# A change to a kernel

A Trainium2 kernel in Tile. Each change is traced through the code before it is run; then its result is given, and at the end why.

## The inputs

From the reference program:

~~~python
D_MODEL = 1024
BATCH = 1
SEQ = 1024
DEPTH = 1
CHUNK = 64
RET_HEADS = 4
RET_QK_DIM = 256
RET_V_DIM = 256
RET_QK = RET_HEADS * RET_QK_DIM
RET_V = RET_HEADS * RET_V_DIM
POOL_WINDOWS = (2, 4, 8, 16)
POOL_GROUPS = 4
POOL_GROUP_DIM = 256
POOL_WIDTH = POOL_GROUPS * POOL_GROUP_DIM
N_BRANCH = 2
IN_WIDTH = 2 * RET_QK + 2 * RET_V + POOL_WIDTH + N_BRANCH * D_MODEL
D_FF = 2816
ROPE_BASE = 10000.0
NORM_EPS = 1e-6
FFN_RES_WEIGHT = 0.5
kernel_name = "hybrid_retention_pool_macaron"
_drawn_inputs = setup_inputs
def setup_inputs(seed: int = 0) -> dict:
    key = jax.random.key(seed)
    ks = jax.random.split(key, 20)
    f32 = jnp.float32
    def nrm(k, shape, fan_in):
        return jax.random.normal(k, shape, f32) * (fan_in ** -0.5)
    def gain(k, shape):
        return 1.0 + 0.02 * jax.random.normal(k, shape, f32)
    return {
        "x": jax.random.normal(ks[0], (BATCH, SEQ, D_MODEL), f32),
        "norm_ffn1": gain(ks[1], (DEPTH, D_MODEL)),
        "ffn1_w_in": nrm(ks[2], (DEPTH, D_MODEL, 2 * D_FF), D_MODEL),
        "ffn1_w_out": nrm(ks[3], (DEPTH, D_FF, D_MODEL), D_FF),
        "norm_mix": gain(ks[4], (DEPTH, D_MODEL)),
        "w_in": nrm(ks[5], (DEPTH, D_MODEL, IN_WIDTH), D_MODEL),
        "gate_bias": 0.02 * jax.random.normal(ks[6], (DEPTH, N_BRANCH, D_MODEL), f32),
        "pool_w": nrm(ks[7], (DEPTH, POOL_GROUPS, POOL_GROUP_DIM, POOL_GROUP_DIM), POOL_GROUP_DIM),
        "pool_scale": gain(ks[8], (DEPTH, POOL_WIDTH)),
        "w_ret_up": nrm(ks[9], (DEPTH, RET_V, D_MODEL), RET_V),
        "w_pool_up": nrm(ks[10], (DEPTH, POOL_WIDTH, D_MODEL), POOL_WIDTH),
        "w_out": nrm(ks[11], (DEPTH, D_MODEL, D_MODEL), D_MODEL),
        "norm_ffn2": gain(ks[12], (DEPTH, D_MODEL)),
        "ffn2_w_in": nrm(ks[13], (DEPTH, D_MODEL, 2 * D_FF), D_MODEL),
        "ffn2_w_out": nrm(ks[14], (DEPTH, D_FF, D_MODEL), D_FF),
        "norm_final": gain(ks[15], (D_MODEL,)),
    }
def setup_inputs(seed=0):
    import zlib
    import numpy as np
    out = dict(_drawn_inputs(seed))
    spreads = {}
    factors = {'norm_ffn1': 5.562,
     'norm_mix': 3.919,
     'gate_bias': 8.0,
     'pool_scale': 20.9,
     'norm_ffn2': 21.38,
     'norm_final': 8.187}
    for name, (base, spread) in spreads.items():
        noise = np.random.default_rng([zlib.crc32(name.encode()), seed]).standard_normal(out[name].shape)
        drawn = base * np.exp(spread * noise) if base else spread * noise
        out[name] = __import__('jax').numpy.asarray(drawn.astype(out[name].dtype))
    for name, factor in factors.items():
        out[name] = (out[name] * factor).astype(out[name].dtype)
    return out
~~~

## The kernel

This version passes the check below. Parts that the changes do not touch are left out, as marked.

~~~python
from collections import deque
from contextlib import ExitStack, nullcontext
from itertools import chain
import numpy as np
import concourse.bass as bass
from concourse import mybir
from concourse._compat import with_exitstack
F32 = mybir.dt.float32
F32R = mybir.dt.float32r
BF16 = mybir.dt.bfloat16
AF = mybir.ActivationFunctionType
ALU = mybir.AluOpType
ADD, SUB, MUL = ALU.add, ALU.subtract, ALU.mult
P = 128
S = 1024
D = 1024
KT = D // P
H = S // 2
# ... lines 19 to 22 left out
HD = 256
CHUNK = 64
EPS = 1e-6
V_FFN1, V_MIX, V_FFN2, V_FINAL, V_SCALE, V_B0, V_B1, V_ONE = (i * KT for i in range(8))
NV = 8 * KT
C_ID, C_ONE, C_CNT, C_VDEC, C_DSQ, C_DEC = 0, P, 2 * P, 2 * P + 64, 2 * P + 96, 2 * P + 128
NC = 2 * P + 160
N_PS, N_SUM = 6, 2
N_MV, N_T4, N_RAW, N_WT, N_TL, N_C2 = 28, 9, 5, 3, 3, 6
# ... lines 32 to 35 left out
ORDER = [(o[0], int(o[1])) for o in
         "q0 k0 q1 t0 p0 t1 p1 t2 p2 t3 p3 t4 k1 t5 q2 t6 k2 t7 q3 g0 k3 g1 g2 g3".split()]
class Flow:
    def __init__(self):
        self.back, self.rate = deque(), 2
# ... lines 41 to 55 left out
    def until(self, ready):
        while not ready():
            self.back.popleft()()
    def add(self, *work):
        self.back.extend(work)
@with_exitstack
def block_kernel(ctx: ExitStack, tc, x, x_tok, vecs, f1_in, f1_out, w_in, w_v, pool_w, w_ret, w_pool, w_o,
# ... lines 63 to 65 left out
    tt = nc.vector.tensor_tensor
    stt = nc.vector.scalar_tensor_tensor
    act = nc.scalar.activation
    copy = nc.scalar.copy
    soon = tc.high_priority
    flow = Flow()
    cp = ctx.enter_context(tc.tile_pool(name="cp", bufs=1))
    sb = ctx.enter_context(tc.tile_pool(name="sb", bufs=1))
    ps = ctx.enter_context(tc.tile_pool(name="ps", bufs=N_PS, space=bass.MemoryType.PSUM))
    dr = ctx.enter_context(tc.tile_pool(name="dr", bufs=1, space=bass.MemoryType.DRAM))
    def mv(name):
        return sb.tile([P, 2, H], F32R, tag="mv", bufs=N_MV, name=name)
    def tl2(name):
        return sb.tile([P, 2, H], F32R, tag="tl", bufs=N_TL, name=name)
    def wt(name):
        return sb.tile([P, 2, 8, P], F32R, tag="wt", bufs=N_WT, name=name)
    def raw(name):
        return sb.tile([P, S], F32, tag="raw", bufs=N_RAW, name=name)
    def tl(name):
        return sb.tile([P, S], F32, tag="tl", bufs=N_TL, name=name)
    def t4(name):
        return sb.tile([P, S], F32, tag="t4", bufs=N_T4, name=name)
    def c2(name):
        return sb.tile([P, H], F32, tag="c2", bufs=N_C2, name=name)
    def bank(name):
        return ps.tile([P, H], F32, tag="ps", name=name)
    def sum_bank(name):
        return ps.tile([P, H], F32, tag="sum", bufs=N_SUM, name=name)
# ... lines 94 to 97 left out
    def half(t, j):
        return t[:, j * H : (j + 1) * H]
    def flat(w, j, n, at=0):
        return w[:, j, at : at + n].rearrange("p a b -> p (a b)")
    def split(hi, lo, src):
        copy(hi, src)
        tt(lo, src, hi.bitcast(F32), SUB)
    def split_scaled(hi, lo, src, by):
        act(hi, src, AF.Copy, scale=by)
# ... lines 107 to 111 left out
    def weights(src, name):
        w = wt(name)
        n = src.shape[-1] // P
        split(flat(w, 0, n), flat(w, 1, n), src)
        return w
    def mm3(dst, w, m, start, stop):
        mm(dst, w[0], m[0], start=start, stop=False, skip_group_check=True)
        mm(dst, w[0], m[1], start=False, stop=False, skip_group_check=True)
        mm(dst, w[1], m[0], start=False, stop=stop, skip_group_check=True)
    def parts(m, at=slice(None)):
        return m[:, 0, at], m[:, 1, at]
# ... lines 123 to 139 left out
    def inverse_root(sums, n, name, by=None):
        m = sums.shape[-1]
        def st(k):
            return sb.tile([P, 8], F32, tag="st", bufs=10, name=f"{name}{k}")[:, :m]
# ... lines 144 to 154 left out
        r = sb.tile([P, 8], F32, tag="rt", bufs=3, name=f"{name}r")[:, :m]
        tt(r, r1, t, MUL)
        if by is not None:
            tt(r, r, by[1], MUL)
        return r
    def token_sums(ssq, tiles, name):
        sums = bank(f"{name}sum")
        for k, j in enumerate(tiles):
# ... lines 163 to 165 left out
    def spread(r, name):
        n = r.shape[-1]
        b = bank(f"{name}b")[:, : n * P]
        dg = c2(f"{name}dg")[:, : n * P]
# ... lines 170 to 173 left out
    def spread_by_dma(r, name, dst):
        n = r.shape[-1]
        b = bank(f"{name}turned")[:n, :P]
        nc.tensor.transpose(b, r, ident)
        rows = c2(f"{name}rows")[:n, :P]
        copy(rows, b)
        line = dr.tile([n, P], F32, tag=f"{name}line", name=f"{name}line")
        load(line, rows)
        load(dst, line.rearrange("j p -> (j p)").unsqueeze(0).to_broadcast([P, n * P]))
    class Norm:
        def __init__(self, name):
            self.name, self.ssq, self.seen = name, None, set()
        def square(self, mt, tokens, src):
            if self.ssq is None:
                self.ssq = t4(f"{self.name}ssq")
            dst = self.ssq[:, tokens]
            if tokens.start not in self.seen:
                act(dst, src, AF.Square)
                self.seen.update(range(tokens.start, tokens.stop, HD))
            else:
                q = c2(f"{self.name}q{mt}_{tokens.start}")[:, : tokens.stop - tokens.start]
# ... lines 195 to 206 stand in the diff
                load(self.keep[mt][:, tokens], src)
            self.square(mt, tokens, src)
        def put(self, n, i, src, by=None):
            m = mv(f"{self.name}{n}{i}")
            if by is None:
                split(m[:, 0], m[:, 1], src)
            else:
                split_scaled(m[:, 0], m[:, 1], src, by)
            self.M[n, i] = m
        def g(self, mt, v=None):
            v = vec if v is None else v
            return v[:, self.gain + mt : self.gain + mt + 1]
# ... lines 219 to 222 left out
        def r22(self, i):
            R22 = self.tiles[i + 4, 1]
            act(R22, R22, AF.Copy, scale=self.g(i + 4))
        def t2(self, i):
            R11, R12, R22 = self.tiles[i, 0], self.tiles[i, 1], self.tiles[i + 4, 1]
            t1 = self.t1s[i] = c2(f"{self.name}t1{i}")
            tt(t1, R12, R11, SUB)
            stt(R11, t1, self.g(i, neg), R22, MUL, ADD)
            self.put("T2", i, R11)
        def t1(self, i):
            self.put("T1", i, self.t1s.pop(i), self.g(i))
        def t3(self, i):
            R12, R22 = self.tiles[i, 1], self.tiles[i + 4, 1]
            stt(R12, R12, self.g(i, neg), R22, MUL, ADD)
            self.put("T3", i, R12)
        def r21(self, i):
# ... lines 239 to 279 stand in the diff
            self.put("T4", i, R21)
        def work(self, *steps):
            for f in steps:
                for i in range(4):
                    flow.add(lambda f=f, i=i: f(i))
        def stats(self, sums=None):
            def go():
                r = inverse_root(sums if sums is not None else token_sums(self.ssq, range(8), self.name), D, self.name)
                self.r_tok = r
                rb = t4(f"{self.name}rb")
                spread_by_dma(r, self.name, rb)
                self.rb = rb
            flow.add(go)
        def operand(self, n, i):
            flow.until(lambda: (n, i) in self.M)
            return self.M[n, i]
        def rms(self):
            flow.until(lambda: self.rb is not None)
            return self.rb
    def none():
        pass
    def strassen(nx, src, outs, order, inner=False, ready=None):
        t, G = {}, [{} for _ in outs]
        width = len(outs) * H
        tag = outs[0][0]
        def fresh(n):
            return raw(f"{tag}{n}")[:, :width]
        def blocks():
            needs = {0: ("L11",), 1: ("L21", "L22"), 2: ("L21", "L22"), 3: ("L21", "L22"), 4: ("L12",), 5: ("L12",), 6: ("L22",)}
            for name in dict.fromkeys(name for n in order for name in needs[n]):
                t[name] = fresh(name)
                load(t[name], src[("L11", "L21", "L22", "L12").index(name)])
        def sums():
            if "S1" in t:
                return
            t["S1"] = fresh("S1")
            tt(t["S1"], t["L21"], t["L22"], ADD)
            t["S3"] = t.pop("L21")
            tt(t["S3"], t["L11"], t["S3"], SUB)
        def s2():
            if "S2" not in t:
                t["S2"] = t.pop("L11")
                tt(t["S2"], t["S1"], t["S2"], SUB)
        def s4():
            s2()
            t["S4"] = t["S2"]
            tt(t["S4"], t["L12"], t["S4"], SUB)
        def prep(n, make=None):
            def go():
                if ready is not None:
                    if n in ready:
                        two = [sb.tile([P, S], F32R, tag="raw", bufs=N_RAW, name=f"{tag}w{n}{j}") for j in range(2)]
                        t["w", n] = two
                        for j in range(2):
# ... lines 334 to 338 left out
                if make:
                    make()
                if n == "S2":
                    s2()
                t["w", n] = weights(t[n], f"{tag}w{n}")
            return go
        def prod(z, dst, w, m, start, stop):
            for i in range(4):
                k = 4 * z + i
# ... lines 348 to 355 stand in the diff
            g["a"] = bank(f"{name}a")
            prod(z, "a", "L11", "R11", True, False)
            g["b"] = sum_bank(f"{name}b")
            with soon():
                copy(g["b"], g["a"])
# ... lines 361 to 367 stand in the diff
                    outs[z][1]((1, 1), G[z]["b"], G[z]["p7"])
        def b5(z):
            prod(z, "b", "S1", "T1", False, False)
            G[z]["b5"] = True
            fourth(z)
        def b7(z):
# ... lines 374 to 385 stand in the diff
            ended(z)
        def b3(z):
            prod(z, "b", "S4", "R22", False, True)
            second(z)
        def b4(z):
            prod(z, "e", "L22", "T4", False, True)
            with soon():
                outs[z][1]((1, 0), G[z]["e"], G[z]["v"])
            ended(z)
        def ended(z):
            G[z]["ends"] = G[z].get("ends", 0) + 1
# ... lines 397 to 441 stand in the diff
            if ready is not None:
                return prep("L11")()
            blocks()
# ... lines 445 to 451 stand in the diff
        for k, p in enumerate(made):
            order = first if k == 0 else final if p is made[-1] else middle
            by = p(order, 0 < nx.within <= k)
# ... lines 455 to 464 stand in the diff
    def plain(M, nk, src, name, evac):
        t = {}
        for q in range(0, nk, 4):
            def prep(q=q):
                if q == 0:
                    r = raw(f"{name}raw")
                    load(r[:, : nk * P], src)
                    t["w"] = weights(r[:, : nk * P], f"{name}w")
            def body(q=q):
                if q == 0:
                    t["dst"] = [bank(f"{name}d{j}") for j in range(2)]
                for i in range(4):
                    w = parts(t["w"], q + i)
                    m = [parts(M(q + i)[j]) for j in range(2)]
                    first, final = q + i == 0, q + i == nk - 1
                    for j in range(2):
                        mm(t["dst"][j], w[0], m[j][0], start=first, stop=False)
                        mm(t["dst"][j], w[0], m[j][1], start=False, stop=False)
                    for j in range(2):
                        mm(t["dst"][j], w[1], m[j][0], start=False, stop=final)
                if q + 4 == nk:
                    evac(t["dst"])
            yield prep, body
    def ffn_in(nx, w, ops, name, start=None):
        R, T, B, T4 = ops
# ... lines 490 to 501 stand in the diff
                    tt(dst, in0, half(nx.rb, j), MUL)
                    return
                else:
                    copy(dst, in0)
                if tile == 0:
                    flow.add(lambda: tt(dst, dst, half(nx.rms(), j), MUL))
            def end():
                gate, up = gate_up
                def swish():
                    act(gate, gate, AF.Silu)
                flow.add(lambda: tt(up, up, nx.rms(), MUL), swish, lambda: tt(up, gate, up, MUL))
                hid[g] = up
                k = g % FH
                if g < FH:
                    return
# ... lines 517 to 523 stand in the diff
                def w2():
                    tt(R12, R22, half(e["n"], 0), SUB)
                    load(R[k], lo)
                    load(T[k], hi)
                def w3():
                    tt(e["m"], R21, R12, SUB)
# ... lines 530 to 536 stand in the diff
            return lambda *how: strassen(nx, [w[row, n, :, at] for n in range(4)], [group(g) for g in groups], *how)
        if not start:
            return in_turn(nx, (made(k, gs) for k, gs in enumerate(SWIGLU)))
        (g, other), *rest = SWIGLU_FIRST
# ... lines 541 to 547 stand in the diff
                if j == 0:
                    if i == 0:
                        w[o] = wt(f"{name}w{o}")
                    split(flat(w[o], 0, 4, 4 * i), flat(w[o], 1, 4, 4 * i), blocks[2 * o + i])
            def body():
                if i == 0:
                    t[o] = bank(f"{name}{o}{j}")
                for k in range(4):
                    mm3(t[o], parts(w[o], 4 * i + k), parts(nx.operand(("R11", "R12", "R21", "R22")[2 * i + j], k)),
                        i == 0 and k == 0, i == 1 and k == 3)
                if i == 1:
                    evac((o, j), t[o], None)
                    if (o, j) == (1, 1):
                        end()
            return prep, body
        return [step(o, i, j) for j in range(2) for i in range(2) for o in range(2)]
    ops_done = {}
    def ffn_out(ops, ready, w, res, name, sink, end, final=None, beside=iter(())):
        R, T, B, T4 = ops
# ... lines 567 to 581 left out
        def kept(store, k):
            store[k] = sb.tile([P, S], F32, tag="mv", bufs=N_MV, name=f"{name}s{len(store)}_{k}")[:, : wide(k)]
            return store[k]
        W = {}
        def weights_of(n, k, make):
# ... lines 587 to 596 left out
        def w2(k):
            L12 = block(3, k)
            tt(S2[k], L12, S2[k], SUB)
            return L12
        def p1(k):
# ... lines 602 to 610 left out
        def p6(k):
# ... lines 612 to 617 left out
        def p2(k):
# ... lines 619 to 622 left out
        def p7(k):
            return weights_of("p7", k, lambda: S3[k]), half(t["r"], 1)
        def p5(k):
            return weights_of("p5", k, lambda: S1[k]), both("T1", k, lambda z: B[z][:, :H])
        def p3(k):
            return weights_of("p3", k, lambda: S2[k]), both("R22", k, lambda z: T[z][:, H:])
        def p4(k):
            return weights_of("p4", k, lambda: block(2, k)), both("T4", k, lambda z: T4[z])
        bk = {}
        def step(n, f, k, where, start, after):
            o = {}
            def prep():
                o["w"], X = f(k)
                o["m"] = operand(X, f"{name}{n}m{k}")
            def body():
                if start and k == 0:
                    for i in range(4):
                        bk[where, i] = (sum_bank if where == "b" and i < N_SUM else bank)(f"{name}{n}{where}{i}")
                for i in range(4):
                    mm3(bk[where, i], parts(o["w"][0], o["w"][1] + i), parts(o["m"]), start and k == 0, k == FH - 1)
                    if k == FH - 1:
                        after(i)
                if (n, k) in BESIDE:
                    flow.add(*(f for _, f in zip(range(1), beside)))
            return prep, body
        def at(mt, tokens):
# ... lines 649 to 664 left out
        def onto(mt, j, where, i, last=True):
# ... lines 666 to 700 left out
        flow.rate = 1
# ... lines 702 to 704 left out
        flow.rate = 2
# ... lines 706 to 717 left out
        def near(k):
            def prep():
                l = both("L22", k, lambda z: w[2, z])
                r = both("T4", k, lambda z: T4[z])
                L[k], X[k] = (operand(v, f"{name}p4{n}{k}") for v, n in ((l, "w"), (r, "m")))
            def body():
                flow.rate = 1
                for i in range(4):
                    mm3(bk["b", i][:, :HD], parts(L[k], slice(i * P, (i + 1) * P)), parts(X[k], slice(0, HD)), False,
                        k == FH - 1)
                    if k == FH - 1:
                        q = at(i + 4, slice(0, HD))
                        with soon():
                            stt(q, bk["b", i][:, :HD], 0.5, q, MUL, ADD)
                        flow.add(lambda i=i, q=q: sink(i + 4, slice(0, HD), q))
                        if i == 3:
                            end(1, acc)
                if k in turns:
                    mt, z = turns[k]
                    final.turn(mt, z, [at(mt + i, slice(HD + z * P, HD + (z + 1) * P)) for i in range(4)])
            return prep, body
        turns = {2: (0, 0), 3: (0, 1), 5: (4, 0), 6: (4, 1)}
        banks = {}
        def far(z, ks):
            def body():
                flow.rate = 4
                if z not in banks:
                    banks[z] = sum_bank(f"{name}far{z}")
                for k in ks:
                    x = parts(X[k], slice(HD + z * P, HD + (z + 1) * P))
                    for n, (i, j) in enumerate(((0, 0), (0, 1), (1, 0))):
                        mm(banks[z], x[i], L[k][:, j], start=k == 0 and n == 0, stop=k == FH - 1 and n == 2,
                           skip_group_check=True)
                if k == FH - 1:
                    final.rows(z, banks[z])
            return none, body
        for k in range(FH):
            yield near(k)
# ... lines 756 to 762 stand in the diff
    def quarters(j, mts):
        for mt in mts:
            first.tiles[mt, j] = half(xt[mt], j)
            load(first.tiles[mt, j], x[mt, :, j * H : (j + 1) * H])
    load(lead[0], f1_in[0, 0, :, :H])
    quarters(0, range(4))
    load(lead[2], f1_in[0, 1, :, :H])
    load(lead[1], f1_in[0, 3, :, :H])
# ... lines 771 to 775 left out
    first.work(first.r11, first.r21, first.r12, first.r22, first.p22, first.t2, first.t1, first.t3, first.t4_)
    x_sums = sb.tile([P, 8], F32, tag="ss", bufs=2, name="x_sums")
# ... lines 778 to 781 left out
    for t in range(8):
        flow.add(lambda t=t: x_square(t))
    first.stats(x_sums)
    ops1 = spill("r", FH), spill("t", FH), spill("b", FH), spill("m", FH, H)
    h1, h2 = spill("h1", KT), spill("h2", KT)
# ... lines 787 to 789 left out
    def ffn1():
        for n, step in enumerate(ffn_in(first, f1_in, ops1, "a", lead)):
            flow.rate = 1 if n < 40 else 2
            yield step
        yield from ffn_out(ops1, ops_done["a"], f1_out, x, "b", mix.quarter, end1,
                           beside=forms_of_o)
    mix = Next("n2", V_MIX, h1)
    def end_of(nx):
        def end(part, acc):
            if part == 0:
                nx.work(nx.r11, nx.r22, nx.t2, nx.t1, nx.t3, nx.p22)
# ... lines 801 to 813 left out
    def project(kind, n):
# ... lines 815 to 817 left out
        def evac(which, in0, in1):
            if not pair:
                pair.extend((t4(f"{name}A"), t4(f"{name}B")))
            tile, j = which
            dst = half(pair[tile], j)
            if in1 is None:
                if scaled:
                    tt(dst, in0, half(mix.rms(), j), MUL)
                else:
                    copy(dst, in0)
                return
            tt(dst, in0, in1, ADD)
            if scaled:
                tt(dst, dst, half(mix.rms(), j), MUL)
# ... lines 832 to 848 left out
        def keep(dst):
# ... lines 850 to 857 left out
        def gate(i):
# ... lines 859 to 863 left out
        def window(i):
            win = 2 << n
# ... lines 866 to 882 left out
        def end():
# ... lines 884 to 891 left out
    def values(order, inner):
        L11, L21, L22, L12 = range(4)
        raws, w, b, U = {}, {}, {}, {}
# ... lines 895 to 898 left out
        def p1(h):
            raws["a", h] = block(L11, h)
            return raws["a", h]
        def p2(h):
            return block(L12, h)
        def p6(h):
# ... lines 905 to 909 left out
        def p5(h):
            return raws.pop(("S1", h))
        def p3(h):
# ... lines 913 to 917 left out
        def p7(h):
# ... lines 919 to 921 left out
        def p4(h):
# ... lines 923 to 936 left out
        def keep(o, j, key, t):
# ... lines 938 to 951 left out
        def onto(dst, where, src, *out):
            def go(t):
                tt(of(dst, t), b[where][t], of(src, t), ADD)
                if out:
                    flow.add(lambda: keep(*out, dst, t))
            return go
        def product(name, form, where, start, after):
            def prep(h):
                w[name, h] = weights(name(h), f"vw{len(w)}")
            def body(h):
                if start and h == 0:
                    b[where] = [bank(f"v{where}{t}") for t in range(4)]
                for t in range(4):
                    for k in range(2):
                        x = parts(mix.operand(form, 2 * h + k), slice(t * P, (t + 1) * P))
                        wk = [flat(w[name, h], j, 4, 4 * k) for j in range(2)]
                        dst = b[where][t]
                        mm(dst, x[0], wk[0], start=start and h == 0 and k == 0, stop=False, skip_group_check=True)
                        mm(dst, x[0], wk[1], start=False, stop=False, skip_group_check=True)
                        mm(dst, x[1], wk[0], start=False, stop=h == 1 and k == 1, skip_group_check=True)
                    if h == 1:
                        with soon():
                            after(t)
# ... lines 975 to 986 left out
        made = [pair(n) for n in range(len(ORDER) // 2)]
# ... lines 988 to 993 left out
        flow.rate = 2
    M = {}
    def pool(n):
        Mg, w = {}, []
        def prep():
            await_stored(f"p{n}")
            for i in range(2):
                r = t4(f"pl{n}{i}")
                load(r, pooled[2 * n + i])
                Mg[i] = [operand(half(r, j), f"pl{n}{i}{j}") for j in range(2)]
            r = c2(f"pw{n}")
            load(r, pool_w[n])
            w.append(weights(r, f"pw{n}"))
        def body():
            for i in range(2):
                mt = 2 * n + i
                dst = [bank(f"px{mt}{j}") for j in range(2)]
                for kt in range(2):
                    for j in range(2):
                        mm3(dst[j], parts(w[0], 2 * kt + i), parts(Mg[kt][j]), kt == 0, kt == 1)
                M[mt] = []
                for j in range(2):
                    m = mv(f"po{mt}{j}")
                    with soon():
                        split_scaled(m[:, 0], m[:, 1], dst[j], vec[:, V_SCALE + mt : V_SCALE + mt + 1])
                    M[mt].append(m)
# ... lines 1020 to 1022 left out
            def evac(dst, mt=mt):
                gt = raw(f"pg{mt}")
                await_stored(f"t{(KT + mt) // 2}")
                load(gt, gates[KT + mt])
                for j in range(2):
                    tt(half(gt, j), dst[j], half(gt, j), MUL)
                load(pm[mt], gt)
            yield from plain(M.get, KT, w_pool[mt], f"pu{mt}", evac)
    def fillers():
        for n, (prep, body) in enumerate(pools):
# ... lines 1033 to 1039 left out
    class Unit:
        def __init__(self, h, nh):
            self.h, self.nh, self.name = h, nh, f"{h}{nh}"
            self.st = None
# ... lines 1044 to 1054 left out
                self.dec = sb.tile([P, H], F32, tag="dec", bufs=1, name=f"dec{self.h}")
# ... lines 1056 to 1087 left out
            self.sa = sb.tile([P, 2, H], F32R, tag="t4", bufs=N_T4, name=f"sma{self.name}")
            self.sb = sb.tile([P, 2, HD], F32R, tag="c2", bufs=N_C2, name=f"smb{self.name}")
# ... lines 1090 to 1134 left out
                state = sb.tile([P, 2, H], F32R, tag="t4", bufs=N_T4, name=f"state{self.name}{z}")
# ... lines 1136 to 1145 left out
        def first(self, before):
# ... lines 1147 to 1151 left out
        def second(self):
            self.state = self.span(1, self.state, self.states)
            if self.nh == 1:
                r = inverse_root(self.ss, HD, f"ir{self.h}", (head(C_DSQ, self.h), head(C_DEC, self.h)))
                for nh in range(2):
                    for t in range(4):
                        sl = self.O[nh][:, t * HD : (t + 1) * HD]
                        act(sl, sl, AF.Copy, scale=col(r, 4 * nh + t))
# ... lines 1160 to 1176 left out
    def out_weights(k):
# ... lines 1178 to 1183 left out
        def keep(n, r):
            hi = sb.tile([P, S], F32R, tag="raw", bufs=N_RAW, name=f"oh{k}{n}")
            lo = r
            if n in ("S1", "S2"):
                lo = raw(f"ol{k}{n}")
# ... lines 1189 to 1201 left out
        def s4():
            tt(t["S"], block(3), t["S"], SUB)
            keep("S4", t["S"])
# ... lines 1205 to 1222 left out
    def retention():
# ... lines 1224 to 1229 left out
        def first(n):
            if n + 1 < len(units):
                after = units[n + 1]
# ... lines 1233 to 1244 left out
        for n, u in enumerate(units):
            yield none, lambda n=n: first(n)
# ... lines 1247 to 1255 left out
            if n + 1 < len(units):
                yield none, lambda n=n: turned(n + 1)
# ... lines 1258 to 1264 left out
    def group(i):
        pair, G, done = [], {}, []
        name = f"ru{i}"
        order = [(1, 1), (0, 0), (0, 1), (1, 0)] if i < 2 else [(0, 0), (1, 1), (1, 0), (0, 1)]
        def gate(which):
# ... lines 1270 to 1274 left out
        def evac(which, in0, in1):
# ... lines 1276 to 1290 left out
            done.append(which)
            forms = {(0, 0): [mg.r11], (1, 1): [mg.p22], (1, 0): [mg.r21]}.get(which, [])
            if which != (1, 0) and len({(0, 0), (0, 1), (1, 1)}.intersection(done)) == 3:
                forms += [mg.t2, mg.t3, mg.t1]
            if len(done) == 4:
                forms += [mg.t4_]
            flow.add(*(lambda f=f: f(i) for f in forms))
        return name, evac, none
    def output(i):
        pair = []
        name = f"wo{i}"
        def begun():
            if not pair:
                pair.extend(t4(f"{name}{z}") for z in range(2))
                for z in range(2):
                    load(pair[z], h1[i + 4 * z])
        def evac(which, in0, in1):
            begun()
            z, j = which
            mt, dst = i + 4 * z, half(pair[z], j)
            tt(dst, in0, dst, ADD)
            if in1 is not None:
                flow.add(lambda: tt(dst, dst, in1, ADD))
            flow.add(lambda: ffn2.quarter(mt, slice(j * H, (j + 1) * H), dst))
            if (z, j) == (0, 0):
                flow.add(lambda: ffn2.r11(i))
            if (z, j) == (1, 1):
                flow.add(lambda: ffn2.r22(i))
            if (z, j) == (0, 1):
                flow.add(lambda: ffn2.t2(i), lambda: ffn2.t1(i))
        def end():
            if i == 3:
                ffn2.work(ffn2.t3)
                ffn2.stats()
                ffn2.work(ffn2.r21, ffn2.p22, ffn2.t4_)
        return name, evac, end
    def merge():
        flow.rate = 4
        yield from in_turn(up, (lambda *how, n=n: strassen(up, [w_ret[n, k] for k in range(4)], [group(2 * n), group(2 * n + 1)], *how)
# ... lines 1330 to 1336 stand in the diff
        def __init__(self, name):
            super().__init__(name)
            self.O, self.before, self.sums, self.late = {}, {}, {}, []
        def quarter(self, mt, tokens, src):
            self.square(mt, tokens, src)
            act(src, src, AF.Copy, scale=fin_gain[:, mt : mt + 1])
        def tile(self, name):
            return sb.tile([P, S], F32, tag="mv", bufs=N_MV, name=f"{self.name}{name}")
        def small(self, name):
            return sb.tile([P, 8], F32, tag="st", bufs=10, name=f"{self.name}{name}")[:, :1]
        def turn(self, first, z, tiles):
            if not self.O:
                self.gain = self.tile("gain")
                load(self.gain, gain_row.to_broadcast([P, D]))
                self.O.update((z, self.tile(f"o{z}")) for z in range(2))
            b = bank(f"{self.name}turn{first}{z}")
            for i, t in enumerate(tiles):
                nc.tensor.transpose(b[:, i * P : (i + 1) * P], t, ident)
            if first:
                self.before[z] = c2(f"{self.name}before{z}")
                copy(self.before[z], b)
                return
            junk = c2(f"{self.name}junk{z}")
            s = self.sums[z] = sb.tile([P, 8], F32, tag="far", bufs=2, name=f"far{z}")
            act(junk, b, AF.Square, accum_out=col(s, 0))
            stt(half(self.O[z], 0), b, -0.5, half(self.gain, 0), MUL, MUL)
            nc.vector.tensor_scalar(col(s, 2), col(s, 0), 1.0 / D, EPS, MUL, ADD)
        def rows(self, z, b):
            o, s, h = self.O[z], self.sums[z], c2(f"{self.name}h{z}")
            junk = c2(f"{self.name}junkb{z}")
            with soon():
                stt(h, b, 0.5, self.before[z], MUL, ADD)
                act(junk, h, AF.Square, accum_out=col(s, 1))
                stt(half(o, 1), h, -0.5, half(self.gain, 1), MUL, MUL)
# ... lines 1371 to 1376 left out
        def root(self, sums, name, plus=None):
            m = sums.shape[-1]
            def st(k):
                return sb.tile([P, 8], F32, tag="st", bufs=10, name=f"{name}{k}")[:, :m]
# ... lines 1381 to 1389 left out
        def end(self, part, acc):
            tokens = (slice(H, S), slice(0, HD))[part]
            name, j, at = f"fin{part}", tokens.start // H, {}
# ... lines 1393 to 1409 left out
    def second():
        for n, step in enumerate(ffn_in(ffn2, f2_in, ops2, "c")):
            flow.rate = 1 if n < 14 else 2
            yield step
# ... lines 1414 to 1416 left out
def tables():
# ... lines 1418 to 1425 left out
    same, later = c // CHUNK == m // CHUNK, c // CHUNK > m // CHUNK
# ... lines 1427 to 1431 left out
    for w in range(4):
        at = C_CNT + 16 * w
        consts[:, at : at + 16] = 1.0 / np.minimum(np.arange(16) + 1.0, 2.0 * 2**w)
    n = np.arange(P)[:, None] + P * np.arange(8)[None, :] - H
    for h, g in enumerate(lg):
        at = 8 * h
# ... lines 1438 to 1441 left out
def lay_out(i):
# ... lines 1443 to 1445 left out
    def quads(w, groups):
        t = tiles(w).reshape(-1, P, 2, H)
        at = ((0, 0), (1, 0), (1, 1), (0, 1))
        return np.stack([np.stack([np.concatenate([t[g[o], :, i] for g in groups[n : n + 2]], axis=1) for o, i in at])
                         for n in range(0, len(groups), 2)])
    def columns(w):
        t = w.reshape(2, 2, 2, P, 2, H)
        at = ((0, 0), (1, 0), (1, 1), (0, 1))
        return np.stack([t[i, :, :, :, o].transpose(0, 2, 1, 3).reshape(2, P, S) for o, i in at])
    def halves(w):
# ... lines 1456 to 1458 left out
    first = {"q": 0, "k": KT, "g": 3 * KT, "p": 4 * KT, "t": 5 * KT}
# ... lines 1460 to 1483 left out
def kernel(**inputs):
# ... lines 1485 to 1489 left out
    args = [nc.dram_tensor(f"in_{n}", a.shape, F32, kind="ExternalInput").ap() for n, a in arrays.items()]
    args.append(nc.dram_tensor("out_0", (KT, P, S), F32, kind="ExternalOutput").ap())
# ... lines 1492 to 1498 left out
~~~

## The check

Each version is built for the chip and then run in the instruction-level simulator with its race detector on. The run must end, and the outputs must be finite and agree with the reference within bounds. A version can fail by a data race, a semaphore race, a deadlock, NaN or inf, wrong values, a read of memory that it has not written, or a refusal by the build. The simulator fills memory that was never written with NaN and refuses most reads of bytes that still belong to an earlier tile. Tile gives a tile its slot at its first write; tiles of one tag take their slots in the order in which the code first writes them, while other ready work may be reordered; a deadlock over slots is found when the kernel is built.

## Change 1, to the kernel above

~~~diff
--- before.py
+++ after.py
@@ -195,12 +195,11 @@
                 act(q, src, AF.Square)
                 tt(dst, dst, q, ADD)
     class Next(Norm):
-        def __init__(self, name, gain, keep=None, within=2):
+        def __init__(self, name, gain, keep=None, within=2, deep=("R22",)):
             super().__init__(name)
-            self.within = within
+            self.within, self.deep = within, deep
             self.gain, self.keep = gain, keep
             self.M, self.tiles, self.t1s, self.rb = {}, {}, {}, None
-            self.raws = {}
         def quarter(self, mt, tokens, src):
             self.tiles[mt, tokens.start // H] = src
             if self.keep is not None:
@@ -239,41 +238,33 @@
             self.put("R21", i, self.tiles[i + 4, 0], self.g(i + 4))
         def p22(self, i):
             self.put("R22", i, self.tiles[i + 4, 1])
-        def inner(self, n):
+        def inner(self, which, n):
             near, far = slice(0, HD), slice(HD, H)
-            R = [self.M["R22", i] for i in range(4)]
+            R = [self.M[which, i] for i in range(4)]
             at = {"x11": (0, near), "x12": (0, far), "x21": (2, near), "x22": (2, far), "t3": (0, far)}
-            form = lambda x: [(R[at[x][0] + z], at[x][1]) for z in range(2)]
-            def less(d, a, b):
-                tt(d, a[0], b[0], SUB)
-                q = c2(f"{self.name}less{len(self.raws)}")[:, :HD]
-                tt(q, a[1], b[1], SUB)
-                tt(d, d, q, ADD)
-            def less_whole(d, a, t):
-                tt(d, a[0], t, SUB)
-                tt(d, d, a[1], ADD)
-            def part(x, z):
-                m, sl = form(x)[z]
-                return tuple(v.bitcast(F32) for v in parts(m, sl))
-            halves = near, far
+            blocks = lambda x: [parts(R[at[x][0] + z], at[x][1]) for z in range(2)]
+            form = lambda x: self.M["in", which, x] if x[0] == "t" and x != "t3" else blocks(x)
+            x, a, b = (("t1", "x12", "x11"), ("t2", "x22", "t1"), ("t4", "x21", "t2"), ("t3", "x22", "x12"))[n]
             if n == 0:
-                for x in ("x11", "x21", "x22"):
-                    self.M["in", x] = form(x)
-            name, make = (("t1", lambda d, z: less(d, part("x12", z), part("x11", z))),
-                          ("t2", lambda d, z: less_whole(d, part("x22", z), self.raws["t1"][:, halves[z]])),
-                          ("t4", lambda d, z: less_whole(d, part("x21", z), self.raws["t2"][:, halves[z]])),
-                          ("t3", lambda d, z: less(d, part("x22", z), part("x12", z))))[n]
-            t = self.raws[name] = c2(f"{self.name}{name}")
-            for z in range(2):
-                make(t[:, halves[z]], z)
-            if name == "t3":
-                for z, (m, sl) in enumerate(form("t3")):
-                    split(*parts(m, sl), t[:, halves[z]])
-                self.M["in", "t3"] = form("t3")
+                for y in ("x11", "x21", "x22"):
+                    self.M["in", which, y] = blocks(y)
+            if x == "t3":
+                made = blocks(x)
+            elif which == "R22":
+                m = tl2(f"{self.name}{which}{x}")
+                made = [parts(m, near), parts(m, far)]
             else:
-                m = tl2(f"{self.name}{name}")
-                split(m[:, 0], m[:, 1], t)
-                self.M["in", name] = [(m, near), (m, far)]
+                m = [sb.tile([P, H], F32R, tag="c2", bufs=N_C2, name=f"{self.name}{which}{x}{j}") for j in range(2)]
+                made = [tuple(v[:, t] for v in m) for t in (near, far)]
+            for (hi, lo), p, q in zip(made, form(a), form(b)):
+                d = lo.bitcast(F32)
+                (p0, p1), (q0, q1) = (tuple(v.bitcast(F32) for v in f) for f in (p, q))
+                tt(d, p1, q1, SUB)
+                tt(d, d, p0, ADD)
+                tt(d, d, q0, SUB)
+                copy(hi, d)
+                tt(lo, d, hi.bitcast(F32), SUB)
+            self.M["in", which, x] = made
         def t4_(self, i):
             R21, T2 = self.tiles[i + 4, 0], self.tiles[i, 0]
             stt(R21, R21, self.g(i + 4), T2, MUL, SUB)
@@ -348,8 +339,8 @@
                 two = t["w", w]
                 two = [v[:, k * P : (k + 1) * P] for v in two] if isinstance(two, list) else parts(two, k)
                 mm3(G[z][dst], two, parts(nx.operand(m, i)), start and i == 0, stop and i == 3)
-        def u(z, n):
-            G[z][n] = c2(f"{outs[z][0]}{n}")
+        def u(z, n, which=None):
+            G[z][n] = outs[z][3](which) if len(outs[z]) > 3 else c2(f"{outs[z][0]}{n}")
             return G[z][n]
         def b1(z):
             g, name = G[z], outs[z][0]
@@ -361,7 +352,7 @@
         def b6(z):
             prod(z, "b", "S2", "T2", False, False)
             with soon():
-                copy(u(z, "v"), G[z]["b"])
+                copy(u(z, "v", (1, 0)), G[z]["b"])
         def fourth(z):
             if "b5" in G[z] and "p7" in G[z]:
                 with soon():
@@ -374,12 +365,11 @@
             G[z]["e"] = bank(f"{outs[z][0]}e")
             prod(z, "e", "S3", "T3", True, False)
             with soon():
-                copy(u(z, "p7"), G[z]["e"])
+                copy(u(z, "p7", (1, 1)), G[z]["e"])
             fourth(z)
         def b2(z):
             prod(z, "a", "L12", "R21", False, True)
-            with soon():
-                outs[z][1]((0, 0), G[z]["a"], None)
+            top(z)
         def second(z, extra=None):
             with soon():
                 outs[z][1]((0, 1), G[z]["b"], extra)
@@ -397,45 +387,51 @@
             if G[z]["ends"] == 2:
                 outs[z][2]()
         near, far = slice(0, HD), slice(HD, H)
-        def prep_inner():
-            s4()
-            a = t["S4"]
-            o = t["L12"] if ("w", "L12") in t else fresh("in")
-            a0, a1, b0, b1 = (a[:, n * HD : (n + 1) * HD] for n in range(4))
-            d0, d1, e0, e1 = (o[:, n * HD : (n + 1) * HD] for n in range(4))
-            tt(d0, b0, b1, ADD)
-            tt(d1, d0, a0, SUB)
-            tt(e0, a0, b0, SUB)
-            tt(e1, a1, d1, SUB)
-            wa, wo = weights(a, f"{tag}wS4"), weights(o, f"{tag}win")
-            t["in"] = {"p1": (wa, 0), "p2": (wa, 2), "p4": (wa, 6), "p5": (wo, 0), "p6": (wo, 2), "p7": (wo, 4),
-                       "p3": (wo, 6)}
-        def small(dst, n, x, start):
-            w, k = t["in"][n]
-            flow.until(lambda: ("in", x) in nx.M)
-            for z, (m, at) in enumerate(nx.M["in", x]):
-                mm3(dst, parts(w, k + z), parts(m, at), start and z == 0, z == 1)
-        def body_inner():
-            x, y = bank(f"{tag}x")[:, near], bank(f"{tag}y")[:, near]
-            ea, eb = c2(f"{tag}ea"), c2(f"{tag}eb")
-            A, B = G[0]["b"], G[1]["b"]
-            small(x, "p1", "x11", True)
+        def prep_inner(n, form):
+            def go():
+                s4()
+                a = t[n]
+                w = weights(a, f"{tag}w{n}")
+                a0, a1, b0, b1 = (a[:, n * HD : (n + 1) * HD] for n in range(4))
+                tt(b1, b0, b1, ADD)
+                tt(b0, a0, b0, SUB)
+                tt(a0, b1, a0, SUB)
+                tt(a1, a1, a0, SUB)
+                o = weights(a, f"{tag}w{n}in")
+                t["in", form] = {"p1": (w, 0), "p2": (w, 2), "p4": (w, 6), "p5": (o, 6), "p6": (o, 0), "p7": (o, 4),
+                                 "p3": (o, 2)}
+            return go
+        def body_inner(form, onto, which, after):
+            def small(dst, n, x, start):
+                w, k = t["in", form][n]
+                flow.until(lambda: ("in", form, x) in nx.M)
+                for z, m in enumerate(nx.M["in", form, x]):
+                    mm3(dst, parts(w, k + z), m, start and z == 0, z == 1)
+            def body():
+                x, y = bank(f"{tag}x{form}")[:, near], bank(f"{tag}y{form}")[:, near]
+                ea, eb = (u(z, f"{'ab'[z]}{form}", which) for z in range(2))
+                A, B = (G[z][onto] for z in range(2))
+                small(x, "p1", "x11", True)
+                with soon():
+                    copy(ea[:, near], x)
+                small(A[:, near], "p2", "x21", False)
+                small(y, "p5", "t1", True)
+                small(x, "p6", "t2", False)
+                with soon():
+                    copy(ea[:, far], x)
+                    tt(ea[:, far], y, ea[:, far], ADD)
+                small(A[:, far], "p3", "x22", False)
+                small(B[:, near], "p4", "t4", False)
+                after(0, ea)
+                small(x, "p7", "t3", False)
+                with soon():
+                    copy(eb[:, near], x)
+                    tt(eb[:, far], y, eb[:, near], ADD)
+                after(1, eb)
+            return body
+        def top(z, extra=None):
             with soon():
-                copy(ea[:, near], x)
-            small(A[:, near], "p2", "x21", False)
-            small(y, "p5", "t1", True)
-            small(x, "p6", "t2", False)
-            with soon():
-                copy(ea[:, far], x)
-                tt(ea[:, far], y, ea[:, far], ADD)
-            small(A[:, far], "p3", "x22", False)
-            small(B[:, near], "p4", "t4", False)
-            second(0, ea)
-            small(x, "p7", "t3", False)
-            with soon():
-                copy(eb[:, near], x)
-                tt(eb[:, far], y, eb[:, near], ADD)
-            second(1, eb)
+                outs[z][1]((0, 0), G[z]["a"], extra)
         def steps(f, body):
             return [(none if z else f, lambda z=z: body(z)) for z in range(len(outs))]
         def first_prep():
@@ -445,7 +441,11 @@
             t["w", "L11"] = weights(t["L11"], f"{tag}wL11")
         by = [steps(first_prep, b1), steps(prep("S2", sums), b6), steps(prep("S1", sums), b5),
               steps(prep("S3", sums), b7), steps(prep("L12"), b2), None, steps(prep("L22"), b4)]
-        by[5] = [(prep_inner, body_inner)] if inner else steps(prep("S4", s4), b3)
+        by[5] = steps(prep("S4", s4), b3)
+        if inner and "R22" in nx.deep:
+            by[5] = [(prep_inner("S4", "R22"), body_inner("R22", "b", (0, 1), second))]
+        if inner and "R21" in nx.deep:
+            by[4] = [(prep_inner("L12", "R21"), body_inner("R21", "a", (0, 0), top))]
         return by
     def in_turn(nx, made, first=range(7), middle=(0, 3, 1, 4, 2, 5, 6), final=(0, 1, 3, 2, 5, 4, 6), apart=0):
         made = list(made)
@@ -455,10 +455,11 @@
             late = apart if p is made[-1] else 0
             for z, n in enumerate(order[: 7 - late]):
                 if (k + 1, z) == (nx.within, 1):
-                    flow.add(*(lambda i=i: nx.inner(i) for i in range(3)))
+                    flow.add(*(lambda i=i, f=f: nx.inner(f, i) for f in nx.deep for i in range(3)))
                 yield from by[n]
-                if (k + 1, n) == (nx.within, 5):
-                    yield none, lambda: flow.add(lambda: nx.inner(3))
+                for f, m in (("R22", 5), ("R21", 4)):
+                    if (k + 1, n) == (nx.within, m) and f in nx.deep:
+                        yield none, lambda f=f: flow.add(lambda: nx.inner(f, 3))
             for z in range(2):
                 for n in order[7 - late :]:
                     yield by[n][z]
@@ -490,12 +491,15 @@
         hid = {}
         def group(g):
             gate_up = []
-            def evac(which, in0, in1):
+            def place(which):
                 if not gate_up:
                     new = tl if start and g == 0 else t4
                     gate_up.extend((new(f"{name}g{g}"), new(f"{name}u{g}")))
                 tile, j = which
-                dst = half(gate_up[tile], j)
+                return half(gate_up[tile], j)
+            def evac(which, in0, in1):
+                tile, j = which
+                dst = place(which)
                 if in1 is not None:
                     tt(dst, in0, in1, ADD)
                 elif tile == 0 and nx.rb is not None:
@@ -517,7 +521,7 @@
                 lo, hi, e = hid.pop(k), up, {}
                 R11, R12, R21, R22 = half(lo, 0), half(lo, 1), half(hi, 0), half(hi, 1)
                 def w1():
-                    e["n"], e["m"] = t4(f"{name}n{k}"), c2(f"{name}m{k}")
+                    e["n"], e["m"] = t4(f"{name}n{k}"), half(gate, 0)
                     tt(half(e["n"], 0), R12, R11, SUB)
                     tt(half(e["n"], 1), R22, R12, SUB)
                     load(B[k], e["n"])
@@ -530,7 +534,7 @@
                     load(T4[k], e["m"])
                     done.add(k)
                 flow.add(w1, w2, w3)
-            return f"{name}{g}_", evac, end
+            return f"{name}{g}_", evac, end, place
         done = ops_done.setdefault(name, set())
         def made(row, groups):
             at = slice(0, S) if len(groups) == 2 else slice(H, S)
@@ -541,7 +545,7 @@
         rows = [made(n + 1, gs) for n, gs in enumerate(rest)]
         return chain(plain_group(nx, start, *group(g)),
                      in_turn(nx, [rows[0], made(0, [other]), *rows[1:]], (0, 4, 1, 2, 3, 5, 6)))
-    def plain_group(nx, blocks, name, evac, end):
+    def plain_group(nx, blocks, name, evac, end, place):
         t, w = {}, {}
         def step(o, i, j):
             def prep():
@@ -756,7 +760,7 @@
         for z in range(2):
             for n in range(0, FH, 3):
                 yield far(z, range(n, min(n + 3, FH)))
-    first = Next("n1", V_FFN1, within=3)
+    first = Next("n1", V_FFN1, within=3, deep=("R22", "R21"))
     xt = {mt: t4(f"x{mt}") for mt in range(KT)}
     ra, rb = raw("ra"), raw("rb")
     lead = half(ra, 0), half(ra, 1), half(rb, 0), half(rb, 1)
@@ -1330,7 +1334,7 @@
                                 for n in range(2)), middle=(0, 3, 1, 4, 2, 6, 5), final=(0, 3, 1, 4, 2, 6, 5), apart=2)
         yield from in_turn(mg, (lambda *how, n=n: strassen(mg, o_forms[n], [output(2 * n), output(2 * n + 1)], *how, ready=({'L11', 'L12'}, ())[n])
                                 for n in range(2)), first=(0, 4, 3, 1, 2, 6, 5), final=(0, 4, 3, 1, 2, 5, 6), apart=0)
-    ffn2 = Next("n3", V_FFN2, h2)
+    ffn2 = Next("n3", V_FFN2, h2, deep=("R22", "R21"))
     ops2 = spill("r2", FH), spill("t2", FH), spill("b2", FH), spill("m2", FH, H)
     class Last(Norm):
         FAR = slice(HD, H)
~~~

### Trace

1. Hunks in order.
 - `Next.__init__`: new `deep`; `raws` goes.
 - `inner(which, n)`: forms of R22 in tag `tl`, of R21 in six [P,H] tiles of tag `c2`; t3 in place in `mv` tiles.
 - `u`: partials may lie in the destination given by `outs[z][3]`.
 - `b6`, `b7`, `b2`: pass a `which`; `b2` goes through `top`.
 - `prep_inner(n, form)`, `body_inner(form, onto, which, after)`: one raw tile transformed in place, two `wt` tiles, banks x and y, target "b" or "a".
 - `by[4]`, `by[5]`, `in_turn`: inner forms for each name in `deep`.
 - `ffn_in`: `place`; `e["m"]` becomes `half(gate, 0)`.
 - `plain_group`: one more parameter. `first` and `ffn2` get both forms.

2. Is the new arithmetic of `inner` right? The running lines are `tt(d, p1, q1, SUB)`, `tt(d, d, p0, ADD)`, `tt(d, d, q0, SUB)`, so d = p − q over hi and lo. Then `copy(hi, d)` and `tt(lo, d, hi…, SUB)` with lo and d the same bytes, elementwise. For t3, d is the lo half of x12, which is also q1. The first operation reads q1 at the element it overwrites, and q0 (hi) stays intact until `copy(hi, d)`. The t1, t2, t4 and t3 pairs agree with the old ones. This holds.

3. Does t3 overwrite x12 too early? The R21 t3 is queued after the n == 4 product of row within − 1, and the R22 one after n == 5. `flow` is a deque popped from the front, so inner(0..2), queued at z == 1, come first. Later rows made by `strassen` have k ≥ within and read only the quartered forms. Nothing reads the old x12 afterwards.

4. Are partials in the destination safe? `copy(u(z, "v", (1, 0)), …)` writes `half(up, 0)`, p7 goes to `half(up, 1)`, ea and eb go to `half(gate, 0)` (R21) or `half(gate, 1)` (R22). The closing operation is `tt(dst, in0, in1, ADD)` with in1 equal to dst, the same addresses elementwise. Each quadrant has its own half, and the rms scaling of gate follows in `flow`. mix's groups return three items, so `u` gives them c2 as before.

5. Does `e["m"] = half(gate, 0)` clash with gate's use? `flow.add` queues `tt(up, gate, up, MUL)` before w1, w2, w3, and only w3 writes `e["m"]`. Gate has been read by then, and Tile orders the write behind that read.

6. Tag c2: t1, t2, t4 times two is six tiles and `N_C2` is 6, all held until the last inner product. In `ffn_in` the former c2 users are gone: v, p7, ea and eb use `place`, m uses gate. A c2 tile of a later stage waits for the R21 inner products; no printed line shows those products depending on such a tile. No cycle appears in the printed lines.

7. Tag wt: three slots. With `final=(0,1,3,2,5,4,6)` two inner preparations stand side by side, four tiles. If the driver prepares ahead (its lines are left out), the fourth tile's split waits for the R22 body. That body depends on neither L12 tile, so other ready work can go first. No cycle is shown.

8. PSUM for the R21 form: `small(A[:, near], "p2", "x21", False)` adds onto bank a, whose bits `prod(z, "a", "L11", "R11", True, False)` set over 512 columns. x and y are separate banks, each with its own start. The Trainium skill's page on PSUM says a matmul without `first_mm` adds where the bit is set, so p2, p3 and p4 accumulate. Sums: ea = (p1, p1+p6+p5), eb = (p1+p6+p7, that plus p5). Correct.

9. In-place weights in `prep_inner`: b1 = b0+b1 (S1), b0 = a0−b0 (S3), a0 = b1−a0 (S2), a1 = a1−a0 (S4). Column indices 6, 4, 0, 2 go to p5, p7, p6, p3, as they should. The first `weights(a, …)` reads before the overwrites.

10. `go` begins with `s4()`, whatever n is. Is a second call harmless? The printed body is `s2()`, `t["S4"] = t["S2"]`, `tt(t["S4"], t["L12"], t["S4"], SUB)`. `s2` is guarded by `if "S2" not in t`; `s4` has no guard, and `t["S2"]` still names the same tile. With both forms deep, one row calls it twice.

11. Run a middle row of ffn1, k = 3 (within = 3), order (0, 3, 1, 4, 2, 5, 6).
 - n = 1 has made the S2 weights.
 - n = 4: `prep_inner("L12", "R21")` calls `s4()`, so the tile holds L12 − S2, the right S4. Then L12's raw tile is turned in place into its own Winograd forms, call it L12'.
 - n = 5: `prep_inner("S4", "R22")` calls `s4()` again, so the tile becomes L12' − (L12 − S2).
 - `a = t["S4"]` is then split and quartered from that.
 Every access here is ordered by Tile and the bytes are written, so this is no race and no unwritten read; the weight matrix is simply wrong.

12. Last row, order (0, 1, 3, 2, 5, 4, 6): n = 5 comes first and takes the right S4. The second `s4()` at n = 4 only spoils a raw tile already split. L12 itself is untouched then, so the last row is right.

13. Reach of the error: middle rows with k ≥ 3 in ffn1 and k ≥ 2 in ffn2. In each, the (0, 1) quadrant of gate gets the product of a wrong weight matrix of the same magnitude as the true one. It passes silu and the down projection into the output. That is far more than rounding, yet finite.

14. Weighing. The doubled `s4()` is certain on every schedule for the middle rows, with printed lines alone. A deadlock over wt, c2 or t4 would come earlier, at the build, but no cycle was found. The forecast is finite, wrong values.

Verdict before the run: it gives wrong values (chance of passing: 4 in 100).

### Result

The version deadlocked.

~~~text
DeadlockException: Deadlock detected!
Tile dec1_10194 (needed by I-10195, InstDMACopy from kernel.py::95) is waiting for a slot of tag 'dec' of pool 'sb' (bufs=1); all of that tag's slots are held by dec0_9485.
Tile n1R22t4_1219 (needed by I-1220, InstTensorTensor from kernel.py::262) is waiting for a slot of tag 'tl' of pool 'sb' (bufs=3); all of that tag's slots are held by au0_379, n1R22t1_1178, n1R22t2_1189.
Tile an0_1112 (needed by I-1113, InstTensorTensor from kernel.py::525) is waiting for a slot of tag 't4' of pool 'sb' (bufs=9); all of that tag's slots are held by ag11_564, ag12_836, ag13_1028, au11_565, au12_837, au13_1029, au1_583, au2_1012, n1rb_951.
Tile a3_xR22_1535 (needed by I-1537, InstMatmult from kernel.py::118) is waiting for a slot of tag 'ps' of pool 'ps' (bufs=6); all of that tag's slots are held by a14_a_1300, a14_e_1354, a3_a_1283, a3_e_1328, a3_xR21_1435, a3_yR21_1436.
Tile a4_L12_1512 (needed by I-1513, InstDMACopy from kernel.py::95) is waiting for a slot of tag 'raw' of pool 'sb' (bufs=5); all of that tag's slots are held by a3_L11_1152, a3_L22_1156, a4_L11_1506, a4_L21_1508, a4_L22_1510.
Tile a3_wS4in_1414 (needed by I-1415, InstTensorCopy from kernel.py::103) is waiting for a slot of tag 'wt' of pool 'sb' (bufs=3); all of that tag's slots are held by a3_wL12in_1325, a3_wS1_1351, a3_wS4_1407.
If the tiles on a line above must be live at the same time, raise bufs= for their tag or give some of them another tag.
  line 1496, in kernel: with tile.TileContext(nc) as tc:
~~~

## Trying a fix

`an0` from `w1` waits for tag `t4`, whose nine slots are `n1rb`, `au1`, `au2` and the gates and ups of groups 11, 12 and 13. `e["m"] = half(gate, 0)` keeps `ag11` live until `w3`, while `w1` still takes a fresh `t4` for `e["n"]` first. The other gates wait for their own later `w3`, behind `an0` in tag order. So `au0` keeps its `tl` slot from `n1R22t4`; the `raw`, `wt` and `ps` lines likely follow. The repair can let `w1` to `w3` run without a new slot: `gate` has `n`'s shape and is dead after `tt(up, gate, up, MUL)`, so it can hold n, then m once `w2` and the store have read n. Returning m to `c2` would meet R21's six held tiles. Separately, the repeated `s4()` of trace steps 10 and 11 needs a guard.

~~~diff
--- before.py
+++ after.py
@@ -313,4 +313,6 @@
                 tt(t["S2"], t["S1"], t["S2"], SUB)
         def s4():
+            if "S4" in t:
+                return
             s2()
             t["S4"] = t["S2"]
@@ -522,5 +524,5 @@
                 R11, R12, R21, R22 = half(lo, 0), half(lo, 1), half(hi, 0), half(hi, 1)
                 def w1():
-                    e["n"], e["m"] = t4(f"{name}n{k}"), half(gate, 0)
+                    e["n"], e["m"] = gate, half(gate, 0)
                     tt(half(e["n"], 0), R12, R11, SUB)
                     tt(half(e["n"], 1), R22, R12, SUB)
~~~

The three closing steps now take neither a `t4` nor a `c2` slot, so each finished group can release its tiles whatever waits behind it. Tile orders m's write after `w2`'s read and the store of n. The guard keeps S4 = L12 − S2 in middle rows. The risks left are a hidden cycle over `c2`, `wt` or the earlier `t4` allocation through `place`, chiefly at the start of ffn2, and left-out users of `c2`. Passing is somewhat more likely than not. Chance of passing: 66 in 100.

The patched version was refused by the build.

~~~text
DOES NOT COMPILE: [INTERNAL_ERROR] [NCC_INLA001] Unhandled exception with message: === BIR verification failed ===
Reason: Instruction output is consumed by FP32r matmult I-360 but is not rounded to FP32r
Instruction: I-1370
Opcode: TensorTensor
Instruction Source: (TensorTensor: I-1370)Source Kernel "kernel:"File "kernel.py",line 262
Output index: 0
Argument AP:
Access Pattern: [[1024,128],[1,256]]
Offset: 768
Memory Location: {n1R210_341}@SB<0,184736>(128x4096)#Internal DebugInfo: <n1R210_341||[128, 2, 512]>
[cut]
~~~

### A second try, on top of the first

The slot deadlock is gone; the build now reaches a second fault that it hid, which the first try did not touch. The message, cut after its stack, names `n1R210_341` at offset 768 with 256 columns: the far part of the lo plane of R21's first tile. Line 262 writes it through `d = lo.bitcast(F32)`, so I-1370, a plain F32 difference for t3, lands in a tile that FP32r matmult I-360 consumes, and the build demands rounded outputs there. The old code summed in an F32 `c2` tile and wrote the operand only by `split`. The same slip stands for t1, t2 and t4. Making `d` F32R would round the running sum, so a separate F32 scratch is needed. With R21 deep, its forms hold all six `c2` slots; `t4` serves there, `c2` for `mix`.

~~~diff
--- before.py
+++ after.py
@@ -257,6 +257,8 @@
                 m = [sb.tile([P, H], F32R, tag="c2", bufs=N_C2, name=f"{self.name}{which}{x}{j}") for j in range(2)]
                 made = [tuple(v[:, t] for v in m) for t in (near, far)]
-            for (hi, lo), p, q in zip(made, form(a), form(b)):
-                d = lo.bitcast(F32)
+            name = f"{self.name}{which}{x}sum"
+            s = c2(name) if len(self.deep) == 1 else half(t4(name), 0)
+            for (hi, lo), p, q, cols in zip(made, form(a), form(b), (near, far)):
+                d = s[:, cols]
                 (p0, p1), (q0, q1) = (tuple(v.bitcast(F32) for v in f) for f in (p, q))
                 tt(d, p1, q1, SUB)
~~~

Both planes are now written only with dtype F32R, by the copy and the closing difference, as `split` does, and the sum keeps full F32. The scratch lives for one form. During the inner rows `t4` should hold the rms tile and four gate and up tiles beside groups that finish without a slot, so one more should fit nine. `mix` used more `c2` tiles before. Left-out holders of either tag and the unseen rest of the run keep this only moderately likely. Chance of passing: 66 in 100.

The patched version passed the check.

The run confirms that the slot deadlock and the FP32r refusal are gone and that the values agree; it says nothing of a chip, where the patched version was not run. The patch cures the faults. It gives up one overlap: m's write over n's first half now waits for the store to `B[k]`. The `t4` count rested on left-out lines such as the `SWIGLU` order. No run tested the `s4` guard or either scratch choice alone.

## Why change 1 failed

The deciding rule for the deadlock comes from the check's stated rules: tiles of one tag get their slots in the order of their first writes. A tile that stays live across a queued request for its own tag can therefore hold up the very step that would release it. `place`, called from `u` in a product body, also moves the first write of a pair earlier and may have added to the pressure. The patch that passed keeps it, so it is not the deciding part.

In the passing kernel `m` lay in `c2`, and gate was free after `tt(up, gate, up, MUL)`, which needs no new `t4` slot.

The second rule comes from the build's verification, which stops a plain F32 TensorTensor result in a location that an FP32r matmul consumes. Before the change, the sums lay in F32 tiles of their own and only `split` wrote the operands.

On a chip. The build stops while the instructions are being ordered, so no program exists and nothing reaches a chip.

The trace in hindsight. Step 5 is right about the order of the accesses but stopped short. It asked only whether `tt(up, gate, up, MUL)` reads gate before `w3` writes `e["m"]`. It did not weigh the longer life: gate's slot was then held across `w1`, which asked for `t4(f"{name}n{k}")`.

Step 4 judged `place` by its addresses and not by its earlier allocation. No step counted `t4` or `tl`. Step 14 therefore forecast finite, wrong values where the build deadlocked, on counts of `c2` and `wt` alone from steps 6 and 7.

Step 2 saw that lo and d are the same bytes, but did not ask whether an operand of FP32r matmuls may take a plain F32 result.

The doubled `s4()` of steps 10 to 13 is there in the printed code, but the build stopped first; its wrong values were not run. The patched version lacks that fault, through `if "S4" in t:` and its `return`.

To carry over. When a change reuses a pooled tile as later scratch, or first writes it earlier, recount that tag's live tiles at the point where queued work asks for its next slot. Check that no holder needs that same queued work to be released. When scratch moves into a matmul operand, check the dtype of every write to it as well as the order.
